# A change to a kernel

A Trainium2 kernel in raw Bass. Each change is traced through the code before it is run; then its result is given, and at the end why.

## The inputs

From the reference program:

~~~python
D_MODEL = 1024
BATCH = 1
SEQ = 256
DEPTH = 2
HEAD_DIM = 64
ROPE_THETA = 10000.0
NORM_EPS = 1e-6
GMLP_GROUPS = 4
GMLP_WIDTH = GMLP_GROUPS * HEAD_DIM
GMLP_CHUNK = 128
DIL_CONFIGS = ((128, 1), (512, 4), (2048, 16))
DIL_HEADS_PER_GROUP = 4
DIL_HEADS = DIL_HEADS_PER_GROUP * len(DIL_CONFIGS)
DIL_WIDTH = DIL_HEADS * HEAD_DIM
DIL_OUT_WIDTH = DIL_HEADS_PER_GROUP * HEAD_DIM
EVEN_IN = 2 * GMLP_WIDTH + 3 * DIL_WIDTH
EVEN_OUT = GMLP_WIDTH + DIL_OUT_WIDTH
MOBA_HEADS = 12
MOBA_WIDTH = MOBA_HEADS * HEAD_DIM
MOBA_BLOCK = 256
MOBA_TOPK = 3
MOBA_Q_CHUNK = 16
CONV_WIDTH = 256
CONV_TAPS = 3
ODD_IN = 3 * MOBA_WIDTH + 3 * CONV_WIDTH
ODD_OUT = MOBA_WIDTH + CONV_WIDTH
D_FF = 2816
N_EXPERTS = 8
TOP_K = 2
D_FF_EXPERT = 3584
N_EVEN = (DEPTH + 1) // 2
N_ODD = DEPTH // 2
kernel_name = "hybrid_gmlp_dilated_moba_shortconv_moe"
_drawn_inputs = setup_inputs
def setup_inputs(seed: int = 0) -> dict:
    key = jax.random.key(seed)
    ks = jax.random.split(key, 22)
    def nrm(k, shape, scale):
        return jax.random.normal(k, shape, jnp.float32) * scale
    def gain(k, shape):
        return 1.0 + 0.02 * jax.random.normal(k, shape, jnp.float32)
    ne, no = N_EVEN, N_ODD
    return {
        'x': nrm(ks[0], (BATCH, SEQ, D_MODEL), 1.0),
        'norm_mix': gain(ks[1], (DEPTH, D_MODEL)),
        'norm_ffn': gain(ks[2], (DEPTH, D_MODEL)),
        'w_in_ab': nrm(ks[3], (ne, D_MODEL, EVEN_IN), D_MODEL ** -0.5),
        'gmlp_v_gain': gain(ks[4], (ne, GMLP_WIDTH)),
        'gmlp_ws': nrm(ks[5], (ne, GMLP_GROUPS, GMLP_CHUNK, GMLP_CHUNK), GMLP_CHUNK ** -0.5),
        'gmlp_bs': 1.0 + 0.1 * jax.random.normal(ks[6], (ne, GMLP_GROUPS, GMLP_CHUNK), jnp.float32),
        'dil_q_gain': gain(ks[7], (ne, HEAD_DIM)),
        'dil_k_gain': gain(ks[8], (ne, HEAD_DIM)),
        'w_out_ab': nrm(ks[9], (ne, EVEN_OUT, D_MODEL), EVEN_OUT ** -0.5),
        'ffn_w_gate': nrm(ks[10], (ne, D_MODEL, D_FF), D_MODEL ** -0.5),
        'ffn_w_up': nrm(ks[11], (ne, D_MODEL, D_FF), D_MODEL ** -0.5),
        'ffn_w_down': nrm(ks[12], (ne, D_FF, D_MODEL), D_FF ** -0.5),
        'w_in_cd': nrm(ks[13], (no, D_MODEL, ODD_IN), D_MODEL ** -0.5),
        'moba_q_gain': gain(ks[14], (no, HEAD_DIM)),
        'moba_k_gain': gain(ks[15], (no, HEAD_DIM)),
        'conv_w': nrm(ks[16], (no, CONV_TAPS, CONV_WIDTH), CONV_TAPS ** -0.5),
        'w_out_cd': nrm(ks[17], (no, ODD_OUT, D_MODEL), ODD_OUT ** -0.5),
        'router_w': nrm(ks[18], (no, D_MODEL, N_EXPERTS), D_MODEL ** -0.5),
        'moe_w_gate': nrm(ks[19], (no, N_EXPERTS, D_MODEL, D_FF_EXPERT), D_MODEL ** -0.5),
        'moe_w_up': nrm(ks[20], (no, N_EXPERTS, D_MODEL, D_FF_EXPERT), D_MODEL ** -0.5),
        'moe_w_down': nrm(ks[21], (no, N_EXPERTS, D_FF_EXPERT, D_MODEL), D_FF_EXPERT ** -0.5),
    }
def setup_inputs(seed=0):
    import zlib
    import numpy as np
    out = dict(_drawn_inputs(seed))
    spreads = {}
    factors = {'gmlp_v_gain': 3.596,
     'dil_q_gain': 3.278,
     'dil_k_gain': 4.932,
     'moba_q_gain': 8.0,
     'moba_k_gain': 8.0}
    for name, (base, spread) in spreads.items():
        noise = np.random.default_rng([zlib.crc32(name.encode()), seed]).standard_normal(out[name].shape)
        drawn = base * np.exp(spread * noise) if base else spread * noise
        out[name] = __import__('jax').numpy.asarray(drawn.astype(out[name].dtype))
    for name, factor in factors.items():
        out[name] = (out[name] * factor).astype(out[name].dtype)
    return out
~~~

## The kernel

This version passes the check below. Parts that the changes do not touch are left out, as marked.

~~~python
from contextlib import ExitStack
import numpy as np
import concourse.bass as bass
from concourse import mybir
F32 = mybir.dt.float32
F32R = mybir.dt.float32r
BF16 = mybir.dt.bfloat16
I32 = mybir.dt.int32
ACT = mybir.ActivationFunctionType
ALU = mybir.AluOpType
AX = mybir.AxisListType
P = 128
SEQ, D = 256, 1024
TT = SEQ // P
KD = D // P
# ... lines 16 to 24 left out
NE = 8
# ... lines 26 to 34 left out
JOB_TILES = 3 * SLABS
JOB_UNITS = JOB_TILES * TILE // UNIT
JOBS_MAX = NE + 3
JCOLS = JOBS_MAX + 1
# ... lines 39 to 45 stand in the diff
R_ROWS = R_CONV + 6
B_DQ, B_DK, B_MQ, B_MK, B_GV = 0, 64, 128, 192, 256
def constant_tables():
    c = np.zeros((P, C_COLS), np.float32)
# ... lines 50 to 55 left out
    ang = np.arange(SEQ, dtype=np.float32)[:, None] * inv[None, :]
    cos, sin = np.cos(ang).astype(np.float32), np.sin(ang).astype(np.float32)
    for t in range(TT):
        rows = slice(t * P, t * P + P)
        c[:, C_COS + t * HD:C_COS + (t + 1) * HD] = np.concatenate([cos[rows], cos[rows]], 1)
# ... lines 61 to 66 stand in the diff
        q = (t * P + p)[:, None]
        k = np.arange(keys)[None, :]
        for g, (window, dil) in enumerate(((128, 1), (512, 4), (2048, 16))):
            seen = (k <= q) & ((q - k) % dil == 0) & ((q - k) // dil <= window // dil)
# ... lines 71 to 73 left out
def weight_stream(w_in_ab, w_out_ab, ffn_g, ffn_u, ffn_d, w_in_cd, w_out_cd):
# ... lines 75 to 89 left out
    units += by_rows(tile(w_out_ab, 0, 4, 0, D))
# ... lines 91 to 107 left out
    last = by_rows(tile(w_out_cd, 4 * P, 4, 0, D))
    units += last[2:] + last[:2] + by_rows(tile(w_out_cd, 0, 4, 0, D))
    first["moe"] = len(units)
    return tiles, units, first, widths
def decoder_trunk(nc, x, norm_mix, norm_ffn, w_in_ab, gmlp_v_gain, gmlp_ws, gmlp_bs, dil_q_gain, dil_k_gain,
# ... lines 113 to 121 left out
    with ExitStack() as ctx:
        base = (nc.sbuf_base + 31) // 32 * 32
        place = [base]
        def at(name, shape, dt, offset):
            return nc.alloc_sbuf_tensor_at(name, [P, *shape], dt, offset=offset)
        def keep(name, shape, dt=F32):
            size = int(np.prod(shape)) * (2 if dt == BF16 else 4)
            t = at(name, shape, dt, place[0])
            place[0] += (size + 31) // 32 * 32
            return t
        raw = keep("raw_ring", [RING, TILE])
        wh = keep("w_hi", [SPLITS, UNIT], F32R)
        wl = keep("w_lo", [SPLITS, UNIT], F32R)
        xres = keep("x_residual", [TT, D])
        cst = keep("const", [C_COLS])
        colpar = keep("col_params", [48])
        router = keep("router", [KD, NE])
# ... lines 139 to 145 stand in the diff
        ws_t = keep("gmlp_wT", [GG, P])
        R0 = place[0]
        act_hi = at("act_hi", [KD, SEQ], F32R, R0)
        act_lo = at("act_lo", [KD, SEQ], F32R, R0 + 8192)
        R1 = R0 + 16384
        end = R1 + 25600
        assert end <= nc.sbuf_usable_end, (end, nc.sbuf_usable_end)
        par_rows = at("par_rows", [P], F32, R1 + 8192)
        row_src = at("row_src", [512], F32, R1 + 8192 + 512)
        ws_in = at("gmlp_ws_in", [GG, P], F32, R1 + 8192 + 512 + 2048)
        xs = at("x_scaled", [TT, D], F32, R1)
        pqk = at("p_qk", [TT, 2 * QW], F32, R1)
        pv = at("p_v", [TT, QW], F32, R1 + 12288)
        uv = at("p_uv", [TT, 2 * GW], F32, R1 + 18432)
        tmp = at("rope_tmp", [2, QW // 2], F32, R1 + 22528)
        qT = at("qT", [6, SEQ], F32, R0)
        kT = at("kT", [6, SEQ], F32, R0 + 6144)
        cat_ab = at("cat_ab", [TT, 512], F32, R0 + 12288)
        cat_c = [at("cat_c0", [QW], F32, R1 + 22528), at("cat_c1", [QW], F32, R1 + 19456)]
        probs = at("probs", [2, 768], F32, R1)
        probs_t = at("probs_T", [2, 768], F32, R1 + 6144)
        conv_z = at("conv_z", [2, SEQ], F32, R1 + 18432)
        conv_y = at("conv_y", [2, SEQ], F32, R0 + 12288)
        conv_b = at("conv_b", [2, SEQ], F32, R0 - 2048)
        fh_hi = at("ffn_h_hi", [2, 4, SEQ], F32R, R1)
        fh_lo = at("ffn_h_lo", [2, 4, SEQ], F32R, R1 + 8192)
        fsg = at("ffn_silu", [2, SEQ], F32, R1 + 16384)
        fh = at("ffn_h", [2, SEQ], F32, R1 + 18432)
        xg_hi = at("xg_hi", [KD, P], F32R, R0)
        xg_lo = at("xg_lo", [KD, P], F32R, R0 + 4096)
        msg = at("moe_silu", [2, SLAB], F32, R0 + 8192)
        mh = at("moe_h", [2, SLAB], F32, R0 + 12288)
# ... lines 178 to 190 stand in the diff
            return ctx.enter_context(nc.semaphore(name))
        slot_loaded = [sem(f"slot_loaded{i}") for i in range(RING)]
        first_part_loaded = sem("first_part_loaded")
        x_loaded, const_loaded, par_loaded = sem("x_loaded"), sem("const_loaded"), sem("par_loaded")
        rows_loaded, ws_loaded, router_loaded = sem("rows_loaded"), sem("ws_loaded"), sem("router_loaded")
        hi_ready, lo_ready, unit_used = sem("hi_ready"), sem("lo_ready"), sem("unit_used")
        dve_chain, act_chain, pool_chain = sem("dve_chain"), sem("act_chain"), sem("pool_chain")
        setup_pe, ws_masked, wsT_ready = sem("setup_pe"), sem("ws_masked"), sem("wsT_ready")
        col_ready, row_ready, rope_ready = sem("col_ready"), sem("row_ready"), sem("rope_ready")
        sq_act, ms_ready, std_ready, rstd_ready = sem("sq_act"), sem("ms_ready"), sem("std_ready"), sem("rstd_ready")
        xs_act, xs_dve = sem("xs_act"), sem("xs_dve")
        xt_done, xt_hi, xt_lo = sem("xt_done"), sem("xt_hi"), sem("xt_lo")
        proj_act = sem("proj_act")
        sq_ready, sq_used = sem("squares_ready"), sem("squares_used")
        head_ms, head_std, head_rstd = sem("head_ms"), sem("head_std"), sem("head_rstd")
# ... lines 206 to 212 stand in the diff
        pT_done, pT_ready, o_done, o_ready = sem("probsT_done"), sem("probsT_ready"), sem("o_done"), sem("o_ready")
        ct_done, ct_hi, ct_lo = sem("catT_done"), sem("catT_hi"), sem("catT_lo")
        sum_done, res_added = sem("sum_done"), sem("residual_added")
        fsg_ready, fh_ready, fh_hi_ready, fh_lo_ready = (
            sem("ffn_silu_ready"), sem("ffn_h_ready"), sem("ffn_h_hi"), sem("ffn_h_lo"))
        cv_copied, cv_z, cv_ready = sem("conv_copied"), sem("conv_z_ready"), sem("conv_ready")
        lg_done, diff_ready, exp_ready, sel_ready = sem("logits_done"), sem("diff_ready"), sem("exp_ready"), sem("sel_ready")
        count_ready = sem("count_tables_ready")
        cnt_done, meta_ready = sem("counts_done"), sem("meta_ready")
        pick_ready, gather_done, xg_hi_ready, xg_lo_ready = (
            sem("pick_ready"), sem("gather_done"), sem("xg_hi_ready"), sem("xg_lo_ready"))
        silu_ready, h_ready = sem("silu_ready"), sem("h_ready")
        hT_done, hT_hi, hT_lo = sem("hT_done"), sem("hT_hi"), sem("hT_lo")
        y_zeroed, y_act, y_dve = sem("y_zeroed"), sem("y_act"), sem("y_dve")
        last_done, last_added = sem("last_done"), sem("last_added")
        comb_done, comb_added = sem("combine_done"), sem("combine_added")
        pickT_done, pickT_ready, zeroed = sem("pickT_done"), sem("pickT_ready"), sem("zeroed")
# ... lines 230 to 236 stand in the diff
        T_SEL, T_RANK, T_GATE, T_LG, T_MX, T_DIFF, T_EXP, T_G1, T_G2, T_DEN = 0, 16, 32, 48, 64, 80, 82, 84, 86, 88
        T_TMP, T_POS, T_OVER, T_OIDX, T_W, T_Q, T_JP, T_JG = 96, 112, 136, 144, 152, 176, 192, 216
        T_F, T_CMP, T_CMP2 = 240, 256, 384
# ... lines 240 to 249 left out
        def split_hi(act, u):
# ... lines 251 to 259 left out
            act.activation(part(wh, u, w), raw_unit(u), ACT.Copy).then_inc(hi_ready, 1)
        def split_lo(dve, u):
# ... lines 262 to 265 left out
            dve.tensor_tensor(part(wl, u, w), raw_unit(u), part(wh, u, w).bitcast(F32),
                              ALU.subtract).then_inc(lo_ready, 1)
        def moe_raw(i, q):
            return raw[:, i % RING, q * UNIT:(q + 1) * UNIT]
        def moe_split_hi(act, j, v):
# ... lines 271 to 275 left out
            act.activation(wh[:, v % SPLITS, :], moe_raw(i, q), ACT.Copy).then_inc(hi_ready, 1)
        def moe_split_lo(dve, j, v):
            i, q = divmod(v, TILE // UNIT)
            dve.wait_ge(hi_ready, j * JOB_UNITS + (U_MOE + v + 1))
            dve.tensor_tensor(wl[:, v % SPLITS, :], moe_raw(i, q), wh[:, v % SPLITS, :].bitcast(F32),
                              ALU.subtract).then_inc(lo_ready, 1)
# ... lines 282 to 328 left out
        def _(sp):
            sp.dma_start(xres[:, :, :], x[0].rearrange("(t p) d -> p t d", p=P)).then_inc(x_loaded, 16)
            sp.dma_start(cst[:, :], const_f32).then_inc(const_loaded, 16)
# ... lines 332 to 373 left out
            sp.wait_ge(meta_ready, 1)
            jobs = sp.value_load(meta[0:1, 0:1], min_val=NE, max_val=JOBS_MAX)
# ... lines 376 to 378 left out
            sp.wait_ge(lo_ready, jobs * JOB_UNITS + (U_MOE - JOB_UNITS + (2 * RING + 1) * (TILE // UNIT)))
# ... lines 380 to 387 left out
        def _(pool):
# ... lines 389 to 391 left out
            pool.dma_start(msk[:, :], const_mask).then_inc(masks_loaded, 16)
# ... lines 393 to 423 left out
            for t in range(TT):
                rs = small[:, HRS + t * GG:HRS + (t + 1) * GG]
# ... lines 426 to 435 left out
            conv_s = rowpar[:, B_GV:B_GV + SEQ]
# ... lines 437 to 439 left out
            for back in (1, 2):
                for c in range(2):
                    step(pool.tensor_scalar(conv_s[:, 0:SEQ - back], conv_z[:, c, 0:SEQ - back],
                                            taps[2 - back][:, c:c + 1], None, ALU.mult))
                    step(pool.tensor_tensor(conv_y[:, c, back:SEQ], conv_y[:, c, back:SEQ],
                                            conv_s[:, 0:SEQ - back], ALU.add))
# ... lines 446 to 448 left out
            pool.memset(rt[:, T_JP:T_JP + TT * JCOLS], -1.0)
            pool.memset(rt[:, T_JG:T_JG + TT * JCOLS], 0.0).then_inc(zeroed, 1)
            pool.tensor_copy(count_t[:, :, :],
# ... lines 452 to 463 stand in the diff
                pe.matmul(out_, sh, mh_, start=start, stop=False)
                pe.matmul(out_, sh, ml_, start=False, stop=False)
                return pe.matmul(out_, sl, mh_, start=False, stop=stop)
            def setup():
                pe.wait_ge(const_loaded, 16)
                pe.wait_ge(par_loaded, 64)
                pe.transpose(ps[:, 0, 0:R_ROWS], par_rows[0:R_ROWS, :], cst[0:R_ROWS, 0:R_ROWS]).then_inc(setup_pe, 1)
            def setup_rows():
                pe.wait_ge(rows_loaded, 80)
                pe.matmul(bank(4), cst[0:1, C_ONE:C_ONE + P], row_src[0:1, :], start=True, stop=True).then_inc(setup_pe, 1)
            def setup_ws():
                pe.wait_ge(ws_masked, 1)
                for g in range(GG):
                    mm = pe.transpose(ps[:, 5, g * P:(g + 1) * P], ws_in[:, g, :], ident)
                mm.then_inc(setup_pe, 1)
            def norm_T(n):
                for q in range(4):
                    pe.wait_ge(xs_act, 2 * n + q // 2 + 1)
                    pe.wait_ge(xs_dve, 2 * n + q // 2 + 1)
                    for kk in range(2):
                        for t in range(TT):
                            k = 2 * q + kk
                            mm = pe.transpose(ps[:, 4 + q, (kk * TT + t) * P:(kk * TT + t + 1) * P],
                                              xs[:, t, k * P:(k + 1) * P], ident)
                    mm.then_inc(xt_done, 1)
# ... lines 489 to 709 left out
            pe.matmul(ps[:, 1, 0:8], up, sel[0], start=True, stop=True)
            pe.matmul(ps[:, 1, 8:16], ones, sel[0], start=True, stop=False)
            pe.matmul(ps[:, 1, 8:16], up, sel[1], start=False, stop=True)
# ... lines 713 to 727 stand in the diff
                for n, b in enumerate((5, 4, 3, 1)):
                    t, half = divmod(n, 2)
                    cs = slice(half * 512, half * 512 + 512)
# ... lines 731 to 733 left out
            def transpose_h(j, i):
# ... lines 735 to 737 left out
                for c in range(4):
                    mm = pe.transpose(ps[:, 4, c * P:(c + 1) * P], mh[:, i % 2, c * P:(c + 1) * P], ident)
                mm.then_inc(hT_done, 1)
            pe.wait_ge(zeroed, 2)
# ... lines 742 to 747 stand in the diff
            with pe.Fori(0, jobs) as j:
                for v, (kind, i) in enumerate(job_steps):
                    if kind == "g" and i == 1:
                        pe.wait_ge(comb_added, j + 1)
                    if kind == "g" and i >= 2:
                        pe.wait_ge(silu_ready, SLABS * j + (i - 1))
                    if kind == "u" and i >= 2:
                        pe.wait_ge(h_ready, SLABS * j + (i - 1))
                    if kind == "d" and i == 0:
                        pe.wait_ge(y_dve, 2 * j + 2)
                    if kind == "d":
                        pe.wait_ge(hT_lo, SLABS * j + (i + 1))
                    for q in range(4):
# ... lines 761 to 764 left out
                        if kind == "d":
# ... lines 766 to 769 left out
                        else:
                            b = (0 if kind == "g" else 2) + i % 2
# ... lines 772 to 777 left out
                    if kind == "g" and i == 0:
                        combine(j)
                    if kind == "g" and i >= 1:
                        transpose_h(j, i - 1)
                    if kind == "g" and i == 2:
                        for t in range(TT):
                            pe.transpose(ps[:, 5, t * P:(t + 1) * P], pick[:, t, :].bitcast(F32), ident)
                        for t in range(TT):
# ... lines 786 to 791 stand in the diff
            pe.wait_ge(xg_lo_ready, 2 * jobs + 2)
            for half in range(2):
                pe.wait_ge(y_dve, 2 * jobs + (half + 1))
                cs = slice(half * 512, half * 512 + 512)
# ... lines 796 to 800 left out
        def _(act):
            def norm(n):
# ... lines 803 to 807 left out
                act.activation(xs[:, 0, :], xres[:, 0, :], ACT.Square, accum_out=small[:, SS:SS + 1]).then_inc(sq_act, 1)
                act.wait_ge(ms_ready, n + 1)
                act.activation(small[:, SD:SD + 2], small[:, MS:MS + 2], ACT.Sqrt).then_inc(std_ready, 1)
                act.wait_ge(rstd_ready, n + 1)
                for half in range(2):
                    cs = slice(half * 512, half * 512 + 512)
                    act.activation(xs[:, 0, cs], xres[:, 0, cs], ACT.Copy, scale=small[:, RS:RS + 1]).then_inc(xs_act, 1)
# ... lines 815 to 818 left out
                for q in range(4):
                    act.wait_ge(xt_done, 4 * n + q + 1)
                    for kk in range(2):
                        k = 2 * q + kk
                        g = gain_rows[n] + k
                        ins = act.activation(act_hi[:, k, :], ps[:, 4 + q, kk * SEQ:(kk + 1) * SEQ], ACT.Copy,
# ... lines 825 to 828 left out
            def project(u0, u1, layer):
                u, c = u0, 0
                while u < u1:
# ... lines 832 to 842 left out
                    else:
                        dst = pqk[:, :, m * 512:m * 512 + ncol] if m < 3 else pv[:, :, (m - 3) * 512:(m - 3) * 512 + ncol]
                        act.activation(dst, ps[:, b:b + TT, 0:ncol], ACT.Copy).then_inc(proj_act, 1)
                    if c == 1 and layer == 0:
                        act.wait_ge(setup_pe, 3)
                        act.activation(ws_t[:, :, :], ps[:, 5, :].rearrange("p (g f) -> p g f", g=GG),
                                       ACT.Copy).then_inc(wsT_ready, 1)
# ... lines 850 to 865 left out
                    if m == 3 and layer == 0:
                        act.wait_ge(gv_ms, 1)
                        act.activation(small[:, HSD:HSD + 8], small[:, HMS:HMS + 8], ACT.Sqrt).then_inc(gv_std, 1)
                        act.preload_act_table(ACT.Exp)
                    c += 1
            def heads_T(layer):
                for i in (0, 2, 4):
                    which, b0 = heads_order[i]
                    act.wait_ge(qkT_done, 6 * layer + i + 1)
                    act.activation((qT, kT)[which][:, 2 * b0:2 * b0 + 2, :],
                                   ps[:, heads_banks[layer][i], :].rearrange("p (b f) -> p b f", b=2), ACT.Copy).then_inc(qkT_act, 1)
            def attention(layer):
                o0 = 8 * layer
                for n in range(9):
# ... lines 880 to 890 left out
                    if n >= 1:
# ... lines 892 to 896 left out
                        act.activation(probs_t[:, m % 2, 0:nb * P],
                                       ps[:, 4:6, :].rearrange("p b f -> p (b f)")[:, 0:nb * P],
                                       ACT.Copy).then_inc(pT_ready, 1)
                    if n == 7 and layer == 1:
                        act.wait_ge(cv_ready, 1)
                        act.wait_ge(s_done, 16)
                        act.activation(act_hi[:, 6:8, :], conv_y[:, :, :], ACT.Copy).then_inc(ct_hi, 1)
            def cat_T(layer):
                for r in range(2 + layer):
                    act.wait_ge(ct_done, 2 * layer + r + 1)
                    act.activation(act_hi[:, 2 * r:2 * r + 2, :],
                                   ps[:, 4 * layer + r, :].rearrange("p (b f) -> p b f", b=2), ACT.Copy).then_inc(ct_hi, 1)
            def ffn():
                u = first["ffn"]
                for s in range(len(widths) + 1):
                    if s < len(widths):
                        for bb in range(widths[s] // P):
# ... lines 914 to 920 left out
                            act.activation(fsg[:, b % 2, :], ps[:, b % 4, 0:SEQ], ACT.Silu).then_inc(fsg_ready, 1)
                            act.wait_ge(fh_ready, b + 1)
                            act.activation(fh_hi[:, s % 2, bb, :], fh[:, b % 2, :], ACT.Copy).then_inc(fh_hi_ready, 1)
# ... lines 924 to 938 left out
            act.activation(router_hl[:, :, 0, :], router[:, :, :], ACT.Copy).then_inc(router_hi_ready, 1)
# ... lines 940 to 944 left out
            for z in range(3):
# ... lines 946 to 948 left out
                if z != 1:
                    act.activation(conv_z[:, :, :] if z == 0 else conv_b[:, :, :],
                                   ps[:, 4 + z, :].rearrange("p (c f) -> p c f", c=2), ACT.Copy).then_inc(cv_copied, 1)
            heads_T(1)
            attention(1)
            cat_T(1)
# ... lines 955 to 963 stand in the diff
            act.preload_act_table(ACT.Silu)
            def gathered(j1):
                for k in range(KD):
                    if k % 4 == 0:
                        act.wait_ge(gather_done, 2 * j1 + (k // 4 + 1))
                    g = gain_rows[3] + k
                    ins = act.activation(xg_hi[:, k, :], ps[:, 1 if k < 4 else 3, (k % 4) * P:(k % 4 + 1) * P], ACT.Copy,
# ... lines 971 to 973 left out
            def turned_h(j, i):
                act.wait_ge(hT_done, SLABS * j + (i + 1))
                act.activation(mh_hi[:, :, :], ps[:, 4, :].rearrange("p (c f) -> p c f", c=4), ACT.Copy).then_inc(hT_hi, 1)
            def y_out(j):
                act.wait_ge(unit_used, j * JOB_UNITS + U_MOE)
                for half in range(2):
                    act.activation(y_hi[:, half * 512:(half + 1) * 512], bank(6 + half), ACT.Copy,
# ... lines 981 to 985 left out
            act.wait_ge(meta_ready, 1)
            jobs = act.value_load(meta[0:1, 0:1], min_val=NE, max_val=JOBS_MAX)
            with act.Fori(0, jobs) as j:
                y_out(j)
                moe_split_hi(act, j, SPLITS - 1)
                for v, (kind, i) in enumerate(job_steps):
                    for w in range(4 * v + SPLITS, min(4 * v + 4 + SPLITS, JOB_UNITS + SPLITS - 1)):
                        moe_split_hi(act, j, w)
                    if kind == "g":
# ... lines 995 to 1000 left out
                        if i == 2:
                            act.wait_ge(pickT_done, j + 1)
                            act.activation(pick_t[:, :, :], ps[:, 5, 0:TT * P].rearrange("p (t f) -> p t f", t=TT), ACT.Copy)
                            act.activation(rt[:, T_GSLOT:T_GSLOT + 1], ps[:, 5, TT * P:TT * P + 1],
                                           ACT.Copy).then_inc(pickT_ready, 1)
# ... lines 1006 to 1010 left out
        def _(dve):
# ... lines 1012 to 1016 left out
            def norm(n):
# ... lines 1018 to 1024 left out
                dve.tensor_scalar(small[:, MS:MS + 2], small[:, SS:SS + 2], 1.0 / D, EPS, ALU.mult,
                                  ALU.add).then_inc(ms_ready, 1)
                dve.wait_ge(std_ready, n + 1)
                dve.reciprocal(small[:, RS:RS + 2], small[:, SD:SD + 2]).then_inc(rstd_ready, 1)
                dve.wait_ge(rstd_ready, n + 1)
                for half in range(2):
                    cs = slice(half * 512, half * 512 + 512)
                    dve.tensor_scalar(xs[:, 1, cs], xres[:, 1, cs], small[:, RS + 1:RS + 2], None,
                                      ALU.mult).then_inc(xs_dve, 1)
# ... lines 1034 to 1059 left out
            def project(u0, u1, layer):
                u, c = u0, 0
                while u < u1:
# ... lines 1063 to 1078 left out
                    if m == "g":
                        for t_ in range(TT):
                            group_sums(uv[:, t_, GW:2 * GW], GG, small[:, HSS + t_ * GG:HSS + (t_ + 1) * GG])
                        dve.tensor_scalar(small[:, HMS:HMS + 8], small[:, HSS:HSS + 8], 1.0 / HD, EPS,
                                          ALU.mult, ALU.add).then_inc(gv_ms, 1)
                    if m in (1, 2):
                        for r in range(2):
# ... lines 1086 to 1088 left out
                            dve.tensor_reduce(sums[:, :, 6 * r:6 * r + 6], tmp[:, :, :].rearrange("p t (h d) -> p t h d", d=HD),
                                              AX.X, ALU.add).then_inc(sq_used, 1)
                    if m == 2:
                        dve.wait_ge(sq_used, 4 * layer + 4)
                        dve.tensor_scalar(small[:, HMS + 8:HMS + HN], small[:, HSS + 8:HSS + HN], 1.0 / HD, EPS,
                                          ALU.mult, ALU.add).then_inc(head_ms, 1)
                        dve.wait_ge(head_std, layer + 1)
                        dve.reciprocal(small[:, HRS + 8:HRS + HN], small[:, HSD + 8:HSD + HN]).then_inc(head_rstd, 1)
# ... lines 1097 to 1099 left out
                    if m == 3 and layer == 0:
                        dve.wait_ge(gv_std, 1)
                        dve.reciprocal(small[:, HRS:HRS + 8], small[:, HSD:HSD + 8]).then_inc(gv_rstd, 1)
# ... lines 1103 to 1109 left out
            def attention(layer):
                o0 = 8 * layer
                dve.wait_ge(masks_loaded, 16)
                for n in range(10):
# ... lines 1114 to 1148 left out
                    if n == 8 and layer == 1:
                        dve.wait_ge(ct_hi, 3)
                        dve.tensor_tensor(act_lo[:, 6:8, :], conv_y[:, :, :], act_hi[:, 6:8, :].bitcast(F32),
                                          ALU.subtract).then_inc(ct_lo, 1)
# ... lines 1153 to 1173 left out
            def cat_T(layer):
                for r in range(2 + layer):
                    dve.wait_ge(ct_hi, 3 * layer + r + 1)
                    dve.tensor_tensor(act_lo[:, 2 * r:2 * r + 2, :], ps[:, 4 * layer + r, :].rearrange("p (b f) -> p b f", b=2),
                                      act_hi[:, 2 * r:2 * r + 2, :].bitcast(F32), ALU.subtract).then_inc(ct_lo, 1)
# ... lines 1179 to 1188 left out
            def ffn():
                u = first["ffn"]
                for s in range(len(widths) + 1):
                    if s < len(widths):
                        for bb in range(widths[s] // P):
# ... lines 1194 to 1201 left out
                            dve.tensor_tensor(fh_lo[:, s % 2, bb, :], fh[:, b % 2, :], fh_hi[:, s % 2, bb, :].bitcast(F32),
                                              ALU.subtract).then_inc(fh_lo_ready, 1)
# ... lines 1204 to 1220 left out
            dve.tensor_tensor(router_hl[:, :, 1, :], router[:, :, :], router_hl[:, :, 0, :].bitcast(F32),
                              ALU.subtract).then_inc(router_lo_ready, 1)
# ... lines 1223 to 1248 left out
            dve.wait_ge(zeroed, 1)
# ... lines 1250 to 1253 left out
            link(dve.tensor_tensor(lgv, lgv, lg2[:, :, 1, :], ALU.add))
# ... lines 1255 to 1258 left out
            dve.tensor_tensor(r(T_DIFF, TT).unsqueeze(2), mx[:, :, 1:2], mx[:, :, 0:1], ALU.subtract).then_inc(diff_ready, 1)
            other = lgv.unsqueeze(2).broadcast_to([P, TT, NE, NE])
            own = lgv.unsqueeze(3).broadcast_to([P, TT, NE, NE])
            lower = cst[:, C_LT:C_LT + 64].rearrange("p (e f) -> p e f", e=NE).unsqueeze(1).broadcast_to([P, TT, NE, NE])
# ... lines 1263 to 1266 left out
            link(dve.tensor_tensor(c1, c1, c2, ALU.add))
            link(dve.tensor_reduce(r2(T_RANK).rearrange("p (t e) -> p t e", t=TT), c1, AX.X, ALU.add))
# ... lines 1269 to 1272 left out
            link(dve.tensor_scalar(r(T_POS, TT * NE), ps[:, 1, 0:TT * NE], 1.0, None, ALU.add))
            dve.tensor_scalar(r(T_OVER, NE), ps[:, 1, TT * NE:TT * NE + NE], P + 0.5, None, ALU.is_gt)
            link(dve.tensor_tensor(r2(T_POS), r2(T_POS), r2(T_SEL), ALU.mult))
            for t in range(TT):
                ins = dve.tensor_scalar(r(T_JP + t * JCOLS, NE), r(T_POS + t * NE, NE), -1.0, None, ALU.add)
            link(ins)
            def job_gates(jn):
                for t in range(TT):
                    jg = rt[:, bass.ds(jn + (T_JG + t * JCOLS), 1)]
                    ins = dve.tensor_copy(rt[:, T_GTOK + t:T_GTOK + t + 1], jg)
                return ins
            def choose(jn):
                for t in range(TT):
# ... lines 1286 to 1291 stand in the diff
                        dve.wait_ge(xg_hi_ready, 2 * j1 + (k // 4 + 1))
                    g = gain_rows[3] + k
                    ins = dve.scalar_tensor_tensor(
                        out=xg_lo[:, k, :], in0=ps[:, 1 if k < 4 else 3, (k % 4) * P:(k % 4 + 1) * P],
                        scalar=colpar[:, g:g + 1], in1=xg_hi[:, k, :].bitcast(F32), op0=ALU.mult, op1=ALU.subtract)
                    if k % 4 == 3:
                        ins.then_inc(xg_lo_ready, 1)
            def turned_h(j, i):
                dve.wait_ge(hT_hi, SLABS * j + (i + 1))
                dve.tensor_tensor(mh_lo[:, :, :], ps[:, 4, :].rearrange("p (c f) -> p c f", c=4),
                                  mh_hi[:, :, :].bitcast(F32), ALU.subtract).then_inc(hT_lo, 1)
            def y_out(j):
                for half in range(2):
                    cs = slice(half * 512, half * 512 + 512)
                    dve.wait_ge(y_act, 2 * j + (half + 1))
                    ins = dve.scalar_tensor_tensor(out=y_lo[:, cs], in0=bank(6 + half), scalar=rt[:, T_GSLOT:T_GSLOT + 1],
                                                   in1=y_hi[:, cs].bitcast(F32), op0=ALU.mult, op1=ALU.subtract)
                    ins.then_inc(y_dve, 1)
            def add_out(j):
                dve.wait_ge(comb_done, j + 1)
                dve.wait_ge(lo_ready, j * JOB_UNITS + U_MOE)
                for n, b in enumerate((5, 4, 3, 1)):
                    t, half = divmod(n, 2)
                    v = xres[:, t, half * 512:(half + 1) * 512]
# ... lines 1316 to 1321 stand in the diff
            link(dve.reciprocal(r(T_G1, TT), r(T_DEN, TT)))
            link(dve.tensor_tensor(r(T_G2, TT), r(T_G1, TT), r(T_EXP, TT), ALU.mult))
            link(dve.tensor_tensor(r2(T_Q), r2(T_SEL), r2(T_TMP), ALU.subtract))
            for t in range(TT):
                ins = dve.tensor_scalar(r(T_Q + t * NE, NE), r(T_Q + t * NE, NE), r(T_G2 + t), None, ALU.mult)
            link(ins)
            for t in range(TT):
                ins = dve.scalar_tensor_tensor(out=r(T_GATE + t * NE, NE), in0=r(T_TMP + t * NE, NE), scalar=r(T_G1 + t),
                                               in1=r(T_Q + t * NE, NE), op0=ALU.mult, op1=ALU.add)
# ... lines 1331 to 1336 left out
            link(dve.tensor_tensor(c1, r(T_OVER, NE).unsqueeze(1).broadcast_to([P, NE, NE]),
                                   cst[:, C_LT:C_LT + 64].rearrange("p (e f) -> p e f", e=NE), ALU.mult))
            link(dve.tensor_reduce(r(T_OIDX, NE), c1, AX.X, ALU.add))
            link(dve.scalar_tensor_tensor(out=r2(T_Q), in0=r2(T_SEL), scalar=-float(P), in1=r2(T_POS), op0=ALU.mult, op1=ALU.add))
            for k in range(JOBS_MAX - NE):
                ins = dve.scalar_tensor_tensor(out=r(T_W + k * NE, NE), in0=r(T_OIDX, NE), scalar=float(k), in1=r(T_OVER, NE),
# ... lines 1343 to 1345 left out
            def dot(a, b, start, dst):
                at_ = T_CMP2 + products[0] * NE
                products[0] += 1
                return dve.tensor_tensor_reduce(r(at_, NE), a, b, 1.0, start, ALU.mult, ALU.add, dst)
            for k in range(JOBS_MAX - NE):
# ... lines 1351 to 1355 left out
                ins = dot(cst[:, C_IOTA:C_IOTA + NE], w, 0.0, r(T_F + 2 + k))
            link(ins)
            link(dve.tensor_reduce(r(T_F), r(T_OVER, NE), AX.X, ALU.add))
            link(dve.tensor_scalar(r(T_F), r(T_F), float(NE), None, ALU.add))
            link(dve.memset(r(T_F + 1), float(NE - 1)))
            dve.tensor_copy(meta[:, 0:5], r(T_F, 5)).then_inc(meta_ready, 1)
# ... lines 1362 to 1366 left out
            dve.wait_ge(meta_ready, 1)
            jobs = dve.value_load(meta[0:1, 0:1], min_val=NE, max_val=JOBS_MAX)
            with dve.Fori(0, jobs) as j:
                y_out(j)
                moe_split_lo(dve, j, SPLITS - 1)
                for v, (kind, i) in enumerate(job_steps):
                    for w in range(4 * v + SPLITS, min(4 * v + 4 + SPLITS, JOB_UNITS + SPLITS - 1)):
                        moe_split_lo(dve, j, w)
                    if kind == "g" and i == 0:
                        add_out(j)
                    if kind == "g" and i >= 1:
# ... lines 1378 to 1386 stand in the diff
                        if i >= 2:
                            dve.wait_ge(hT_done, SLABS * j + (i - 1))
                        dve.tensor_tensor(mh[:, i % 2, :], msg[:, i % 2, :], bank(2 + i % 2), ALU.mult).then_inc(h_ready, 1)
                    if kind == "d" and i == SLABS - 2:
                        turned_h(j, SLABS - 1)
                        gathered(j + 1)
            y_out(jobs)
            for n in range(2 * TT):
# ... lines 1395 to 1397 left out
                dve.tensor_tensor(v, v, bank(QUARTER_BANKS[n]), ALU.add).then_inc(last_added, 1)
# ... lines 1399 to 1401 left out
def kernel(**inputs):
# ... lines 1403 to 1406 left out
    for name in _INS:
        a = np.ascontiguousarray(inputs[name])
        arrays[f"in_{name}"] = a
        args.append(nc.dram_tensor(f"in_{name}", a.shape, mybir.dt.from_np(a.dtype), kind="ExternalInput").ap())
    for name, a in zip(("const_f32", "const_mask"), constant_tables()):
        arrays[name] = a
        args.append(nc.dram_tensor(name, a.shape, mybir.dt.from_np(a.dtype), kind="ExternalInput").ap())
    args.append(nc.dram_tensor("out", (1, SEQ, D), F32, kind="ExternalOutput").ap())
# ... lines 1415 to 1417 left out
~~~

## The check

Each version is built for the chip and then run in the instruction-level simulator with its race detector on. The run must end, and the outputs must be finite and agree with the reference within bounds. A version can fail by a data race, a semaphore race, a deadlock, NaN or inf, wrong values, a read of memory that it has not written, or a refusal by the build. The simulator fills memory that was never written with NaN and refuses most reads of bytes that still belong to an earlier tile.

## Change 1, to the kernel above

~~~diff
--- before.py
+++ after.py
@@ -39,7 +39,9 @@
 OUT_CD_ORDER = (6, 7, 4, 5, 0, 1, 2, 3)
 C_ID, C_IOTA, C_UP, C_ONE = 0, 128, 256, 384
 C_COS, C_SIN, C_LT = 512, 640, 768
-C_COLS = C_LT + 64
+C_TOK = C_LT + 64
+C_COLS = C_TOK + 2
+EMPTY = 1024
 M_DIL0, M_DIL1, M_CAUSAL = 0, 384, 1152
 M_COLS = M_CAUSAL + 256
 R_MIX, R_FFN, R_BS, R_CONV = 0, 16, 32, 36
@@ -61,6 +63,8 @@
         c[:, C_SIN + t * HD:C_SIN + (t + 1) * HD] = np.concatenate([-sin[rows], sin[rows]], 1)
     e = np.arange(NE)
     c[:, C_LT:C_LT + 64] = (e[None, :] < e[:, None]).reshape(1, 64)
+    for t in range(TT):
+        c[:, C_TOK + t] = p + t * P - EMPTY
     m = np.zeros((P, M_COLS), np.float32)
     for t, base in ((0, M_DIL0), (1, M_DIL1)):
         keys = P * (t + 1)
@@ -139,7 +143,7 @@
         router_hl = keep("router_hi_lo", [KD, 2, NE], F32R)
         small = keep("small", [352])
         meta = keep("meta", [8], I32)
-        xs_lo = at("x_scaled_lo", [TT, D], F32R, place[0])
+        slot_row = keep("slot_row", [1], I32)
         msk = keep("masks", [M_COLS], BF16)
         rope_t = keep("rope_tables", [4, TT, HD])
         rowpar = keep("row_params", [512])
@@ -178,13 +182,14 @@
         mh_hi = at("moe_hT_hi", [4, P], F32R, R1)
         mh_lo = at("moe_hT_lo", [4, P], F32R, R1 + 2048)
         y_hi = at("moe_y_hi", [D], F32R, R1 + 4096)
-        xs_hi = at("x_scaled_hi", [TT, D], F32R, R1 + 8192)
+        xg_rows = at("xg_rows", [D], F32, R1 + 8192)
         y_lo = at("moe_y_lo", [D], F32R, R1 + 16384)
         pick = at("pick", [TT, P], F32R, R1 + 20480)
         pick_t = at("pick_T", [TT, P], F32R, R1 + 21504)
         rt = at("routing", [520], F32, R1 + 22528)
         count_t = at("count_tables", [2, P], BF16, R1 + 24608)
         sel_b = at("selected", [TT, NE], BF16, R1 + 25120)
+        x_rows = nc.dram_tensor("x_rows", (SEQ, D), F32, kind="Internal").ap()
         ps = ctx.enter_context(nc.psum_tensor("psum", [P, 8, 512], F32))
         ident = cst[:, C_ID:C_ID + P]
         def sem(name):
@@ -206,7 +211,8 @@
         q_roped, k_roped = sem("q_roped"), sem("k_roped")
         gv_ms, gv_std, gv_rstd, gv_ready = sem("gv_ms"), sem("gv_std"), sem("gv_rstd"), sem("gv_ready")
         router_hi_ready, router_lo_ready = sem("router_hi_ready"), sem("router_lo_ready")
-        xs_hi_ready, xs_lo_ready, masks_loaded = sem("xs_hi_ready"), sem("xs_lo_ready"), sem("masks_loaded")
+        masks_loaded, x_rows_stored, x_rows_gathered = sem("masks_loaded"), sem("x_rows_stored"), sem("x_rows_gathered")
+        slot_row_done, slot_row_ready = sem("slot_row_done"), sem("slot_row_ready")
         qkT_done, qkT_act, qkT_dve = sem("qkT_done"), sem("qkT_act"), sem("qkT_dve")
         gy_done, gcat_ready = sem("gy_done"), sem("gcat_ready")
         s_done, max_ready, p_ready = sem("scores_done"), sem("max_ready"), sem("probs_ready")
@@ -230,7 +236,7 @@
         out_stored = sem("out_stored")
         SS, MS, SD, RS = 0, 2, 4, 6
         HSS, HMS, HSD, HRS, HN = 16, 72, 128, 184, 56
-        MX, NM, LS, RL = 240, 264, 288, 312
+        MX, NM, LS, RL, PT = 240, 264, 288, 312, 336
         def head_sums(at_, which, t):
             c = at_ + 8 + (which * TT + t) * HEADS
             return small[:, c:c + HEADS]
@@ -452,12 +458,28 @@
                              cst[:, C_UP:C_UP + 2 * P].rearrange("p (n f) -> p n f", n=2)).then_inc(count_ready, 1)
             pool.memset(pick_t[:, :, :].bitcast(F32), 0.0)
             pool.memset(y_lo[:, :].bitcast(F32), 0.0)
-            pool.wait_ge(xs_hi_ready, 1)
+            pool.memset(xg_rows[:, :], 0.0)
             pool.wait_ge(xs_act, 8)
             pool.wait_ge(xs_dve, 8)
-            pool.tensor_tensor(xs_lo[:, :, :], xs[:, :, :], xs_hi[:, :, :].bitcast(F32), ALU.subtract).then_inc(xs_lo_ready, 1)
-            pool.wait_ge(xs_lo_ready, 1)
+            pool.dma_start(x_rows.rearrange("(t p) d -> p t d", p=P), xs[:, :, :]).then_inc(x_rows_stored, 16)
+            pool.wait_ge(x_rows_stored, 16)
             pool.memset(y_hi[:, :].bitcast(F32), 0.0).then_inc(zeroed, 1)
+            def gather_rows(j1, first_job):
+                if first_job:
+                    pool.wait_ge(zeroed, 2)
+                else:
+                    pool.wait_ge(gather_done, 2 * j1)
+                pool.wait_ge(slot_row_ready, j1 + 1)
+                pool.tensor_tensor(small[:, PT:PT + 1], small[:, MX:MX + 1], small[:, MX:MX + 1], ALU.max)
+                pool.indirect_dma_start(
+                    out=xg_rows[:, :], out_offset=None, in_=x_rows[:, :],
+                    in_offset=bass.IndirectOffsetOnAxis(ap=slot_row[:, 0:1], axis=0),
+                    bounds_check=SEQ - 1, oob_is_err=False).then_inc(x_rows_gathered, 16)
+            gather_rows(0, True)
+            pool.wait_ge(meta_ready, 1)
+            jobs = pool.value_load(meta[0:1, 0:1], min_val=NE, max_val=JOBS_MAX)
+            with pool.Fori(0, jobs) as j:
+                gather_rows(j + 1, False)
         @block.tensor
         def _(pe):
             def three(out_, sh, sl, mh_, ml_, start, stop):
@@ -713,15 +735,18 @@
             pe.matmul(ps[:, 1, 16:24], ones, sel[0], start=True, stop=False)
             pe.matmul(ps[:, 1, 16:24], ones, sel[1], start=False, stop=True).then_inc(cnt_done, 1)
             def gather(j1):
-                pe.wait_ge(xs_lo_ready, 1)
-                pe.wait_ge(pick_ready, j1 + 1)
+                pe.wait_ge(x_rows_gathered, 16 * j1 + 16)
                 for k in range(KD):
-                    o = ps[:, 1 if k < 4 else 3, (k % 4) * P:(k % 4 + 1) * P]
-                    for t in range(TT):
-                        pe.matmul(o, xs_hi[:, t, k * P:(k + 1) * P], pick[:, t, :], start=t == 0, stop=False)
-                        mm = pe.matmul(o, xs_lo[:, t, k * P:(k + 1) * P], pick[:, t, :], start=False, stop=t == TT - 1)
+                    mm = pe.transpose(ps[:, 1 if k < 4 else 3, (k % 4) * P:(k % 4 + 1) * P],
+                                      xg_rows[:, k * P:(k + 1) * P], ident)
                     if k % 4 == 3:
                         mm.then_inc(gather_done, 1)
+            def slot_rows(j1):
+                pe.wait_ge(pick_ready, j1 + 1)
+                for t in range(TT):
+                    mm = pe.matmul(ps[:, 5, 0:1], pick[:, t, :].bitcast(F32), cst[:, C_TOK + t:C_TOK + t + 1],
+                                   start=t == 0, stop=t == TT - 1)
+                mm.then_inc(slot_row_done, 1)
             def combine(j):
                 pe.wait_ge(y_dve, 2 * j + 2)
                 pe.wait_ge(xg_lo_ready, 2 * j + 2)
@@ -742,6 +767,7 @@
             for half in range(2):
                 mm = pe.matmul(bank(6 + half), pick_t[:, 0, :], y_hi[:, 0:512], start=True, stop=True)
             mm.then_inc(y_zeroed, 1)
+            slot_rows(0)
             gather(0)
             pe.wait_ge(meta_ready, 1)
             jobs = pe.value_load(meta[0:1, 0:1], min_val=NE, max_val=JOBS_MAX)
@@ -786,6 +812,9 @@
                             mm = pe.matmul(ps[:, 5, TT * P:TT * P + 1], pick[:, t, :].bitcast(F32),
                                            rt[:, T_GTOK + t:T_GTOK + t + 1], start=t == 0, stop=t == TT - 1)
                         mm.then_inc(pickT_done, 1)
+                    if kind == "g" and i == 3:
+                        pe.wait_ge(pickT_ready, j + 1)
+                        slot_rows(j + 1)
                     if kind == "d" and i == SLABS - 2:
                         transpose_h(j, SLABS - 1)
                         gather(j + 1)
@@ -955,9 +984,6 @@
             for u in range(first["out_cd"], first["moe"]):
                 split_hi(act, u + SPLITS)
             norm(3)
-            act.wait_ge(xs_act, 8)
-            act.wait_ge(xs_dve, 8)
-            act.activation(xs_hi[:, :, :], xs[:, :, :], ACT.Copy).then_inc(xs_hi_ready, 1)
             act.preload_act_table(ACT.Exp)
             act.wait_ge(diff_ready, 1)
             act.activation(rt[:, T_EXP:T_EXP + 2], rt[:, T_DIFF:T_DIFF + 2], ACT.Exp).then_inc(exp_ready, 1)
@@ -1286,6 +1312,9 @@
                     jp = rt[:, bass.ds(jn + (T_JP + t * JCOLS), 1)]
                     ins = dve.tensor_scalar(pick[:, t, :], cst[:, C_IOTA:C_IOTA + P], jp, None, ALU.is_equal)
                 ins.then_inc(pick_ready, 1)
+            def slot_rows(j1):
+                dve.wait_ge(slot_row_done, j1 + 1)
+                dve.tensor_scalar(slot_row[:, 0:1], ps[:, 5, 0:1], float(EMPTY), None, ALU.add).then_inc(slot_row_ready, 1)
             def gathered(j1, halves=(0, 1)):
                 for k in range(KD // 2 * halves[0], KD // 2 * (halves[-1] + 1)):
                     if k % 4 == 0:
@@ -1316,6 +1345,7 @@
                     ins = dve.tensor_tensor(v, v, bank(b), ALU.add)
                 ins.then_inc(comb_added, 1)
             choose(0)
+            slot_rows(0)
             moe_split_lo(dve, 0, 0)
             dve.wait_ge(exp_ready, 1)
             link(dve.tensor_scalar(r(T_DEN, TT), r(T_EXP, TT), 1.0, None, ALU.add))
@@ -1378,9 +1408,10 @@
                         turned_h(j, i - 1)
                     if kind == "g" and i == 2:
                         dve.wait_ge(pickT_done, j + 1)
-                        dve.wait_ge(gather_done, 2 * j + 2)
                         job_gates(j + 1)
                         choose(j + 1)
+                    if kind == "g" and i == 4:
+                        slot_rows(j + 1)
                     if kind == "u":
                         dve.wait_ge(silu_ready, SLABS * j + (i + 1))
                         dve.wait_ge(unit_used, j * JOB_UNITS + (U_MOE + 4 * v + 4))
~~~

### Trace

1. Hunks in order.
 - Constants: `C_TOK = 832`, `C_COLS = 834`, `EMPTY = 1024`. Column `C_TOK + t` holds p + 128t - 1024.
 - Buffers: `slot_row` [1] I32 is kept, and `xs_lo` and `xs_hi` are gone. `xg_rows` [D] F32 sits at R1+8192, and DRAM `x_rows` is (256, 1024).
 - Semaphores: `xs_hi_ready` and `xs_lo_ready` are gone. `x_rows_stored`, `x_rows_gathered`, `slot_row_done` and `slot_row_ready` are new. `PT = 336` is in `small`.
 - Pool: memset of `xg_rows`, a DMA of `xs` to DRAM, memset of `y_hi`, `gather_rows`, and a new Pool loop.
 - PE: `gather` transposes `xg_rows` into banks 1 and 3. `slot_rows` writes bank 5, column 0, before the loop and at g3.
 - ACT: the copy to `xs_hi` and its waits are removed.
 - DVE: `slot_rows` reads bank 5 before the loop and at g4. The `gather_done` wait before `choose` is removed.

2. Space. The constant row goes from 832*4 = 3328 bytes to 3336, padded to 3360 (+32). `slot_row` adds 32 more. Growth is 64 bytes. The total cannot be formed, since lines are left out. Inside R1, `xg_rows` covers 8192..12288, `y_lo` starts at 16384, and `mh_hi`, `mh_lo` and `y_hi` fill 0..8192. None of these overlap.

3. Is `small[:, 336]` free? `RL` = 312 plus 24 ends at 336, and `small` has 352 columns. `small[:, MX]` is a column of the attention maxima, long written by this phase. The max result goes to PT, which no printed line reads.

4. The index values. `pick[:, t, :]` is one-hot by slot. For an occupied slot holding token r the matmul gives r - 1024, and `+ float(EMPTY)` gives r in 0..255. An empty slot gives 0 + 1024 = 1024, above `bounds_check=SEQ - 1`, with `oob_is_err=False`, so that row is left alone. `pool.memset(xg_rows[:, :], 0.0)` makes it finite in the first job, and later it holds a finite stale row. Its gate from `rt[:, T_GTOK + t]` through `pick` is zero, and its `pick_t` row is zero. Values are small integers, exact in fp32, so neither NaN nor wrong values come from here.

5. Operand rules. Pool touches only SBUF and DRAM. The bank 5 read is on DVE, which may read PSUM and writes int32 to SBUF. The indirect DMA is issued from GpSimd, the engine the Trainium skill's DMA page assigns to indirect transfers. PE operands are F32 in SBUF and outputs are F32 in PSUM, with banks 1 and 3 holding four 128-column transposes each. All legal.

6. Bank 5 by hand. For job j, `combine(j)` uses banks 5, 4, 3, 1, and PE waits `comb_added` at g1. At g2 PE writes `pick` transposes and the gate column there, ACT copies them out, and `pickT_ready` becomes j+1. At g3 PE executes `pe.wait_ge(pickT_ready, j + 1)` and then `slot_rows(j + 1)`, which also needs `pick_ready` j+2, given by DVE's `choose(j + 1)` at g2. DVE reads at g4 after `slot_row_done` j+2. The next `combine` waits `y_dve` 2(j+1)+2, issued by DVE after that read and completed in queue order (strict FIFO), so bank 5 is free.

7. Does the removed DVE `gather_done` wait leave `pick` exposed? `gather` no longer reads `pick`. The remaining readers are `slot_rows(j)` and the g2 matmuls, both earlier in PE order than the `pickT_done` increment that DVE still awaits.

8. Gather loop. First trip: `zeroed` 2, `slot_row_ready` 1, DMA, `x_rows_gathered` 16, PE `gather(0)`, `gather_done` 2. In the loop at j = 0: Pool waits `gather_done` 2 and `slot_row_ready` 2, and then `gather(1)` waits 32. With jobs = 8 the last Pool trip is j = 7: `gather_done` 16, `slot_row_ready` 9, and PE waits 16*8+16 = 144. Only one gather is in flight at a time, so the shared semaphore is sound. DVE rewrites `slot_row` for j+1 after its own `gathered(j)`, which awaited `xg_hi_ready`, raised by ACT after its wait for `gather_done`, so the older DMA has finished reading. No cycle appears.

9. Is `pool.memset(xg_rows)` safe against older readers? R1+8192..12288 held `probs_t` and `fh_lo`. The earlier unchanged `pick_t` memset (R1+21504) overlays `cat_c1`, whose PE transposes follow every attention matmul on PE. The wait that frees it is in lines left out, so nothing is claimed beyond that.

10. Removed waits. Old Pool: `wait_ge(xs_hi_ready, 1)`, `xs_act` 8, `xs_dve` 8, then `xs_lo_ready`. The ACT instruction raising `xs_hi_ready` stood after `norm(3)`. ACT's `norm` holds `act.wait_ge(xt_done, 4 * n + q + 1)` for q = 0..3, so `xt_done` was at least 16. The old Pool wait therefore carried two facts: that the `xs_hi` copy was done, and that PE had finished all of `norm_T(3)`.

11. What does the new memset of `y_hi` overwrite? `y_hi` is R1+4096..8192. `xs` is R1..8192 with token tile t = 1 at R1+4096. The two are the same bytes. Readers of `xs[:, 1, :]` are the store DMA and PE's `pe.transpose(..., xs[:, t, k * P:(k + 1) * P], ident)` in `norm_T(3)`.

12. Which new waits stand before it? `xs_act` 8 and `xs_dve` 8 say only that both halves of `xs` were written. PE's q = 2 and q = 3 transposes start on exactly those values (2*3 + 1 + 1 = 8). `x_rows_stored` 16 says the DMA has read `xs`, and PE has no part in it. The DMA's roughly 2 µs likely hides the hazard in time but orders nothing. PE raises `xt_done` 13..16 on these transposes, and no printed Pool line after the `xs_act` wait takes it.

13. Could something else close it? An unseen Pool wait before the rt memsets would have to reach `xt_done` 16, but the `xs_act` 8 wait that follows would then be pointless. `pe.wait_ge(zeroed, 2)` orders PE's later work after the memset, the opposite direction. So PE reads of `xs[:, 1, :]` and Pool's write of `y_hi` are unordered, since the removed chain was the only printed one.

14. Weighing. Arithmetic, operands, bank 5 and the loop counts hold. The fault expected first is a read/write race on R1+4096..8192 between `norm_T(3)` and `pool.memset(y_hi...)`. The detector should report it even where timing spares the data. The forecast is a data race.

Verdict before the run: it fails with a data race (chance of passing: 12 in 100).

### Result

The version was refused by the build.

~~~text
AssertionError: tensor_tensor on nc.gpsimd: max with in0 dt.float32, in1 dt.float32 and out dt.float32 has no Pool-engine datapath: with a floating-point out the Pool engine runs only pow, or add, subtract and mult on floating-point inputs (neuron-cc: NCC_IBIR766 "the Pool engine only supports pow/add/subtract/mult for float TensorTensor", or NCC_IXCG966 / NCC_IXCG083 when in0 is a 32- or 64-bit integer); use nc.vector.tensor_tensor
  line 1446, in kernel: decoder_trunk(nc, *args)
  line 393, in decoder_trunk: @block.gpsimd
  line 478, in _: gather_rows(0, True)
  line 473, in gather_rows: pool.tensor_tensor(small[:, PT:PT + 1], small[:, MX:MX + 1], small[:, MX:MX + 1], ALU.max)
~~~

## Trying a fix

The message refuses `max` on nc.gpsimd because in0, in1 and out are all float32; with a float output the Pool engine runs only pow, or add, subtract and mult. The call is the change's own line in `gather_rows`, reached through `gather_rows(0, True)`, which puts the maximum of `small[:, MX]` with itself into `PT`. Step 5 passed the operands by memory only. No printed line reads `PT`, so its value is free, and a repair needs only an operation Pool has: `ALU.add` keeps the Pool instruction, its operands and its place behind the waits. No other printed float tensor_tensor on Pool uses an operation outside the list. The build stopped before any run, so the race of steps 11 to 13 remains untested; `pool.wait_ge(xt_done, 16)` supplies the missing order, since `norm_T(3)` brings that count to 16.

~~~diff
--- before.py
+++ after.py
@@ -464,4 +464,5 @@
             pool.dma_start(x_rows.rearrange("(t p) d -> p t d", p=P), xs[:, :, :]).then_inc(x_rows_stored, 16)
             pool.wait_ge(x_rows_stored, 16)
+            pool.wait_ge(xt_done, 16)
             pool.memset(y_hi[:, :].bitcast(F32), 0.0).then_inc(zeroed, 1)
             def gather_rows(j1, first_job):
@@ -471,5 +472,5 @@
                     pool.wait_ge(gather_done, 2 * j1)
                 pool.wait_ge(slot_row_ready, j1 + 1)
-                pool.tensor_tensor(small[:, PT:PT + 1], small[:, MX:MX + 1], small[:, MX:MX + 1], ALU.max)
+                pool.tensor_tensor(small[:, PT:PT + 1], small[:, MX:MX + 1], small[:, MX:MX + 1], ALU.add)
                 pool.indirect_dma_start(
                     out=xg_rows[:, :], out_offset=None, in_=x_rows[:, :],
~~~

Float add is on the message's list, and the sum lands only in `PT`. Four norms of four increments make `xt_done` 16, all raised before PE waits for `zeroed`, so the added wait closes no cycle and orders the `y_hi` memset after the transposes. The build had passed the space assertion. The remaining risks are a later refusal, perhaps of the indirect DMA, and an unseen reader of `xg_rows` bytes. A pass is more likely than not. Chance of passing: 75 in 100.

The patched version failed with a data race.

~~~text
RaceCondition: Single-core race (core 0)
WRITE(small_57) without proper synchronization with prior op WRITE(small_57) which is Pool instruction #123, but this WRITE is only synchronized with Pool instructions through #122.
Prior Instruction I-750 :  PL TensorTensor wait:S[slot_row_ready]>=1 out=[dt.float32@small_57_set+336:[[352, 128], [1, 1]]] in=[dt.float32@small_57_set+240:[[352, 128], [1, 1]], dt.float32@small_57_set+240:[[352, 128], [1, 1]]] op=AluOpType.add 
Current Instruction I-777 :  PL TensorTensor wait:S[slot_row_ready]>=R[Pool_tmp_774] out=[dt.float32@small_57_set+336:[[352, 128], [1, 1]]] in=[dt.float32@small_57_set+240:[[352, 128], [1, 1]], dt.float32@small_57_set+240:[[352, 128], [1, 1]]] op=AluOpType.add 
~~~

### A second try, on top of the first

The first fault is gone: the build accepts `add`, and the run got as far as another fault that the refusal had hidden. Instruction #123 is I-750, the `tensor_tensor` of `gather_rows(0, True)`; the current I-777 is the same line inside the Pool loop. Both write `small` column 336, `PT`. Pool is synchronized with its own instructions only through #122, because I-750 raises no semaphore and no wait takes its completion. `gather_done` and `slot_row_ready` come from PE and DVE, and `x_rows_gathered` covers the DMA, not the add. A repair can give each write an increment that the next one awaits. A semaphore of its own does so: entering with j1 at least 1, j1 earlier adds exist, so the wait is for j1. The left-out count on `pool_chain` stays untouched.

~~~diff
--- before.py
+++ after.py
@@ -213,5 +213,5 @@
         router_hi_ready, router_lo_ready = sem("router_hi_ready"), sem("router_lo_ready")
         masks_loaded, x_rows_stored, x_rows_gathered = sem("masks_loaded"), sem("x_rows_stored"), sem("x_rows_gathered")
-        slot_row_done, slot_row_ready = sem("slot_row_done"), sem("slot_row_ready")
+        slot_row_done, slot_row_ready, pt_written = sem("slot_row_done"), sem("slot_row_ready"), sem("pt_written")
         qkT_done, qkT_act, qkT_dve = sem("qkT_done"), sem("qkT_act"), sem("qkT_dve")
         gy_done, gcat_ready = sem("gy_done"), sem("gcat_ready")
@@ -470,7 +470,9 @@
                     pool.wait_ge(zeroed, 2)
                 else:
+                    pool.wait_ge(pt_written, j1)
                     pool.wait_ge(gather_done, 2 * j1)
                 pool.wait_ge(slot_row_ready, j1 + 1)
-                pool.tensor_tensor(small[:, PT:PT + 1], small[:, MX:MX + 1], small[:, MX:MX + 1], ALU.add)
+                pool.tensor_tensor(small[:, PT:PT + 1], small[:, MX:MX + 1], small[:, MX:MX + 1],
+                                   ALU.add).then_inc(pt_written, 1)
                 pool.indirect_dma_start(
                     out=xg_rows[:, :], out_offset=None, in_=x_rows[:, :],
~~~

Trip j = 0 waits for `pt_written` 1, raised by the add before the loop, and each later trip waits for one more, so every write of `PT` follows its predecessor's completion. The next increment stands after the wait in Pool's order, so it cannot race, and the wait depends on earlier Pool work only, so no cycle forms. One semaphore is added. The remaining risk is a fault later in the job loop, which the stopped run may not have reached. Chance of passing: 80 in 100.

The patched version passed the check.

The run confirms that the build accepts the add and that no race on `PT` or the `y_hi` bytes remains for the check; the patched version was not run on a chip. The patch cures the faults for the check. Pool's memset of `y_hi` gives up its overlap with `norm_T(3)`, and as the changed version without `pool.wait_ge(xt_done, 16)` did not get past the build, its need is not proven. That the four `norm_T` calls stand before PE's wait for `zeroed` rests on lines left out. No printed line reads `PT`, so `pt_written` orders the two writes that the detector named and changes no value that the printed code uses. Dropping the unread add would also have removed the `PT` writes.

## Why change 1 failed

The rule that decides the refusal comes from the build's message: it joins the ALU operation to the dtypes, and shape, column and semaphore values play no part. The Trainium skill's GPSIMD page puts elementwise add, mul and max under VectorE as a choice of engine; for a float `tensor_tensor` `max` the build's message makes it a refusal.

The second fault has its own rule, as the detector applies it here: when two Pool instructions write the same bytes, a semaphore wait that covers the first one's completion, or an explicit drain, must stand before the second, even though both stand in the same Pool queue. A wait on other engines' work does not supply that when no part of that work awaited the first write.

Before the change neither rule was broken, since that kernel passed the check. The printed Pool `tensor_tensor` calls used only `ALU.add` and `ALU.subtract`. The printed loop over `back` does rewrite `conv_s` on Pool, but through `step`, whose body is left out.

On a chip. The build refuses this version, so no program exists and nothing reaches a chip.

The trace in hindsight. Step 5 went wrong. It closed with "All legal" after going through memories, the bank 5 read, the indirect DMA and the PE operands, and never tested the ALU operation of the added Pool instruction. The printed `ALU.max`, the `pool.` prefix and the F32 default of `keep` were enough to raise the question. Step 14 repeated the error by listing the operands among what holds, and so forecast a data race for a version that the build refuses.

Step 3 had that instruction in hand, but asked only whether column 336 was free, whether the input had been written and whether the result was read. It did not ask what orders one write of that column before the next. Step 8 followed the loop's semaphores for the DMA and the transposes, and left the max out, so the race reported after the first try was missed too.

The race of steps 10 to 14, PE's transposes of `xs[:, 1, :]` against the memset of `y_hi`, was never put to a run: the build stopped the first version, and the patched version already holds the wait for it. Its arithmetic holds: `xt_done` reaches 4*3 + 3 + 1 = 16, and R1+4096 to R1+8192 is shared. It stays likely and unproven, and step 14 ranked it ahead of a refusal that was certain.

To carry over. When a change adds a Pool `tensor_tensor`, check its ALU operation together with the input and output dtypes, as well as its memories: by the message, a floating-point output allows only pow, or add, subtract and mult on floating-point inputs. Make that check before ranking any race, because a refusal by the build comes first. Then, if the instruction runs more than once, in a loop or once before it and again inside it, look for the wait or explicit drain that orders each write of its output after the one before, even when nothing reads the result.
